# A change to a kernel

A Trainium2 kernel in Tile. Each change is traced through the code before it is run; then its result is given, and at the end why.

## The inputs

From the reference program:

~~~python
D_MODEL = 1024
BATCH = 1
SEQ = 1024
DEPTH = 1
HEAD_DIM = 64
MIX_WIDTH = D_MODEL
A_HEADS = MIX_WIDTH // (2 * HEAD_DIM)
A_KV_HEADS = max(1, A_HEADS // 4)
B_HEADS = MIX_WIDTH // HEAD_DIM - A_HEADS
A_WIDTH = A_HEADS * HEAD_DIM
A_KV_WIDTH = A_KV_HEADS * HEAD_DIM
B_WIDTH = B_HEADS * HEAD_DIM
IN_WIDTH = A_WIDTH + 2 * A_KV_WIDTH + 3 * B_WIDTH
IN_SPLITS = (A_WIDTH, A_WIDTH + A_KV_WIDTH, A_WIDTH + 2 * A_KV_WIDTH,
             A_WIDTH + 2 * A_KV_WIDTH + B_WIDTH, A_WIDTH + 2 * A_KV_WIDTH + 2 * B_WIDTH)
ROPE_THETA = 10000.0
GRID_W = 64
Q_BLOCK = 128
DILATED_PATTERNS = ((128, 1), (512, 4), (2048, 16))
SUBSEQ_BLOCK = 64
N_GROUPS = 4
EXPERTS_PER_GROUP = 8
N_EXPERTS = N_GROUPS * EXPERTS_PER_GROUP
TOP_K = 2
D_EXPERT = D_MODEL // 2
MOE_BLOCK = 512
EPS = 1e-6
NEG_INF = -1e30
kernel_name = "hymba_axial_gqa_longnet_hmoe_encoder"
_drawn_inputs = setup_inputs
def setup_inputs(seed: int = 0) -> dict:
    key = jax.random.key(seed)
    ks = jax.random.split(key, 20)
    f32 = jnp.float32
    def nrm(k, shape, scale):
        return jax.random.normal(k, shape, f32) * scale
    def gain(k, shape):
        return 1.0 + 0.02 * jax.random.normal(k, shape, f32)
    return {
        "x": jax.random.normal(ks[0], (BATCH, SEQ, D_MODEL), f32),
        "norm1_g": gain(ks[1], (DEPTH, D_MODEL)),
        "w_in": nrm(ks[2], (DEPTH, D_MODEL, IN_WIDTH), D_MODEL ** -0.5),
        "q_norm_g": gain(ks[3], (DEPTH, HEAD_DIM)),
        "k_norm_g": gain(ks[4], (DEPTH, HEAD_DIM)),
        "out_norm_a_g": gain(ks[5], (DEPTH, A_WIDTH)),
        "out_norm_b_g": gain(ks[6], (DEPTH, B_WIDTH)),
        "w_out": nrm(ks[7], (DEPTH, MIX_WIDTH, D_MODEL), MIX_WIDTH ** -0.5),
        "norm2_g": gain(ks[8], (DEPTH, D_MODEL)),
        "router_group_w": nrm(ks[9], (DEPTH, D_MODEL, N_GROUPS), D_MODEL ** -0.5),
        "router_group_b": nrm(ks[10], (DEPTH, N_GROUPS), 0.01),
        "router_expert_w": nrm(ks[11], (DEPTH, D_MODEL, N_EXPERTS), D_MODEL ** -0.5),
        "router_expert_b": nrm(ks[12], (DEPTH, N_EXPERTS), 0.01),
        "w_gate": nrm(ks[13], (DEPTH, N_EXPERTS, D_MODEL, D_EXPERT), D_MODEL ** -0.5),
        "w_up": nrm(ks[14], (DEPTH, N_EXPERTS, D_MODEL, D_EXPERT), D_MODEL ** -0.5),
        "w_down": nrm(ks[15], (DEPTH, N_EXPERTS, D_EXPERT, D_MODEL), D_EXPERT ** -0.5),
        "final_norm_g": gain(ks[16], (D_MODEL,)),
    }
def setup_inputs(seed=0):
    import zlib
    import numpy as np
    out = dict(_drawn_inputs(seed))
    spreads = {}
    factors = {'q_norm_g': 2.941,
     'k_norm_g': 3.447,
     'out_norm_a_g': 3.767,
     'out_norm_b_g': 3.562,
     'norm2_g': 2.99,
     'router_group_b': 4.781,
     'router_expert_b': 5.988,
     'final_norm_g': 2.862}
    for name, (base, spread) in spreads.items():
        noise = np.random.default_rng([zlib.crc32(name.encode()), seed]).standard_normal(out[name].shape)
        drawn = base * np.exp(spread * noise) if base else spread * noise
        out[name] = __import__('jax').numpy.asarray(drawn.astype(out[name].dtype))
    for name, factor in factors.items():
        out[name] = (out[name] * factor).astype(out[name].dtype)
    return out
~~~

## The kernel

This version passes the check below. Parts that the changes do not touch are left out, as marked.

~~~python
# ... lines 1 to 5 stand in the diff
from concourse import mybir
from concourse.bass import ds
from concourse._compat import with_exitstack
F32 = mybir.dt.float32
F32R = mybir.dt.float32r
BF = mybir.dt.bfloat16
I32 = mybir.dt.int32
U32 = mybir.dt.uint32
AF = mybir.ActivationFunctionType
OP = mybir.AluOpType
AX = mybir.AxisListType
P = 128
S = 1024
D = 1024
NT = S // P
HD = 64
NE = 32
FE = 512
# ... lines 24 to 42 stand in the diff
def _tables():
    p = np.arange(P)
    tok = 128 * np.arange(NT)[None, :] + p[:, None]
    def inv_freq(dim):
# ... lines 47 to 55 left out
    def add(mult):
# ... lines 57 to 69 left out
    eye = np.eye(P, dtype=np.float32)
# ... lines 71 to 79 left out
    slots = np.broadcast_to(np.arange(P, dtype=np.float32), (P, P))
    mats = np.concatenate([eye, tri, small, slots], 1)
    back = (p[None, None, :] == 4 * (p % 32)[:, None, None] + np.arange(4)[None, :, None]).astype(np.float32)
    return {"tab_a": tab_a, "tab_b": tab_b, "masks": masks.astype(np.float32), "mats": mats, "back": back}
def _dram(t, offset, ap):
    return bass.AP(tensor=t.tensor, offset=t.offset + offset, ap=ap)
def _all(t, n, offset=0):
    return _dram(t, offset, [[0, P], [1, n]])
def _tokens(t, j):
    return t[0, P * j:P * j + P]
@with_exitstack
def tile_encoder(ctx, tc, I, out):
    nc = tc.nc
    V, A, G, T = nc.vector, nc.scalar, nc.gpsimd, nc.tensor
    def act(o, i, f=AF.Copy, **kw):
        A.activation(o, i, f, **kw)
    def rstd(o, ss, n):
        G.tensor_scalar(o, ss, 1.0 / n, EPS, op0=OP.mult, op1=OP.add)
        return G.tensor_tensor(o, o, small[:, 36:36 + o.shape[1]], op=OP.pow).ins
    def split(hi, lo, src, eng=None):
        act(hi, src)
        (eng or V).tensor_tensor(lo, src, hi, op=OP.subtract)
    const = ctx.enter_context(tc.tile_pool(name="const", bufs=1))
    dram = ctx.enter_context(tc.tile_pool(name="dram", bufs=1, space=bass.MemoryType.DRAM))
    psum = {}
    def banks_for(stack, **bufs):
        psum.clear()
# ... lines 107 to 113 stand in the diff
    A.dma_start(mats, I["mats"])
    eye, tri, small, slots = mats[:, 0:128], mats[:, 128:256], mats[:, 256:320], mats[:, 320:448]
    eyer = const.tile([P, P], F32R, name="eyer")
    V.tensor_copy(eyer, eye)
    trib = const.tile([P, P], BF, name="trib")
    V.tensor_copy(trib, tri)
    oneb = const.tile([P, P], BF, name="oneb")
# ... lines 121 to 123 left out
    bv_d = dram.tile([2, S, 512], F32, name="bv_d")
    xn_d = dram.tile([S, D], F32, name="xn_d")
    y_d = dram.tile([S, D], F32, name="y_d")
    slot_d = [dram.tile([MAXC * NE, 2], I32, name=f"slot_d{i}") for i in range(4)]
    more_d = dram.tile([256, 4], I32, name="more_d")
    count = const.tile([1, 1], I32, name="count")
    proj = ctx.enter_context(tc.tile_pool(name="proj", bufs=1))
    q_a = proj.tile([P, NT, 512], F32, name="q_a")
# ... lines 132 to 138 stand in the diff
    u_lo = [inp.tile([P, 8, P], F32R, name=f"ul{j}") for j in range(NT)]
    tab_b = inp.tile([P, NT, 128], F32, name="tab_b")
    tab_q = inp.tile([P, NT, 128], F32, name="tab_q")
    kst = att.enter_context(tc.tile_pool(name="kst", bufs=2))
# ... lines 143 to 146 left out
    def load_chunk(n):
        w_raw[n] = []
        for kk in range(4):
            raw = inp2.tile([P, 2, 256], F32, name="raw", bufs=5)
# ... lines 151 to 153 left out
    def split_chunk(n):
        w_in[n] = []
        for kk in range(4):
            wh = inp2.tile([P, 2, 256], F32R, name="wih", bufs=6)
            wl = inp2.tile([P, 2, 256], F32R, name="wil", bufs=6)
# ... lines 159 to 185 left out
    def job(n, jp):
        ps = bank("ip", [P, 2, 256])
        for k in range(8):
            wh, wl = (w[:, k % 2] for w in w_in[n][k // 2])
# ... lines 190 to 195 left out
        what, c0, _ = chunks[n]
# ... lines 197 to 223 left out
    def run(g):
        for _ in g:
            pass
# ... lines 227 to 234 left out
        st = tmp.tile([P, NT, 2, HD], F32R, name="k_st", bufs=1)
# ... lines 236 to 245 left out
        qh = qst.tile([P, NT, 2, HD], F32R, name="q_st", bufs=1)
# ... lines 247 to 260 left out
    first = ExitStack()
    f1 = first.enter_context(tc.tile_pool(name="f1", bufs=1))
    f2 = first.enter_context(tc.tile_pool(name="f2", bufs=2))
    tab_k = f1.tile([P, NT, 128], F32, name="tab_k")
    kv_a = f1.tile([P, NT, 256], F32, name="kv_a")
    g1 = f1.tile([P, D], F32, name="g1")
    rows_x = {}
    def first_sums(j):
        x = f2.tile([P, D], F32, name="x", bufs=3)
        nc.sync.dma_start(x, _tokens(I["x"], j))
        ss = f2.tile([P, 2], F32, name="ss", bufs=3)
        junk = f2.tile([P, D], BF, name="junk", bufs=1)
        act(junk, x, AF.Square, accum_out=ss[:, 0:1])
# ... lines 274 to 283 left out
    for j in range(NT):
        x, ss, _ = rows_x[j]
# ... lines 286 to 315 left out
    def prepare_keys():
        for g in range(2):
            k2, k1 = yield from keys(kv_a[:, :, 64 * g:64 * g + 64], kst, f1)
            v = kst.tile([P, NT, P], F32R, name="v_st")
            split(v[:, :, 0:64], v[:, :, 64:128], kv_a[:, :, 128 + 64 * g:192 + 64 * g])
            kv[g] = k2, k1, v
            yield
    todo = prepare_keys()
    for jp in range(4):
        run(job(1, jp))
        for _ in range(2):
            next(todo, None)
    run(todo)
    first.close()
    def rest_of_projection():
        for n in range(2, 9):
            if n not in w_raw:
                load_chunk(n)
            split_chunk(n)
            if n + 1 < 9:
                load_chunk(n + 1)
            for jp in range(4):
                yield from job(n, jp)
# ... lines 339 to 349 left out
        act(p, s, AF.Exp, scale=0.125)
# ... lines 351 to 353 left out
    def attend(n, stages, steps, ahead, pace):
# ... lines 355 to 367 left out
        for h in range(n):
            coming = [stage(d - 1 - a, h + 1 + a) for a in range(d) if h + 1 + a < n]
            for front, back in steps(h, state.pop(h)):
                front()
                waiting.append(back)
# ... lines 373 to 382 left out
        for back in waiting:
# ... lines 384 to 404 left out
    def steps_a(h, state):
# ... lines 406 to 408 left out
        for b in range(2):
# ... lines 410 to 425 left out
            def back(kt, b=b, st=st):
# ... lines 427 to 439 left out
                    r = pp.tile([P, 4], F32, name="rden")
# ... lines 441 to 446 left out
    side = rest_of_projection()
    due = 0.0
    while side is not None:
        next(turns, None)
        due += RATE
        while due >= 1:
            due -= 1
            if next(side, side) is side:
                side = None
                break
    part.update(pl=SH_P2, s=SH_S2)
# ... lines 458 to 483 stand in the diff
        G.memset(t[64:66].bitcast(F32), 1.0)
    G.memset(v_w[:, :, 64:65].bitcast(F32), 1.0)
    G.memset(v_c[:, :, :, 64:65].bitcast(F32), 1.0)
    def load_v(h, what):
        for part in range(2 if h < 8 else 0):
            to, hs = slice(65 * part, 65 * part + 64), slice(64 * h, 64 * h + 64)
            if what == "w":
                nc.sync.dma_start(v_w[:, :, to].bitcast(F32), bv_d[part, :, hs].rearrange("(j p) c -> p j c", p=P))
# ... lines 492 to 499 left out
    def prepare_b(h, _):
# ... lines 501 to 514 left out
        junk = qst2.tile([P, 256], F32, name="junk", bufs=1)
        for c in range(4):
# ... lines 517 to 519 left out
            for t in range(2):
                V.tensor_tensor_reduce(junk, ps[:, t], mask_c[:, t], 1.0, NEG, op0=OP.add, op1=OP.max,
                                       accum_out=mc[:, c, t:t + 1])
            yield
        return k2, q2, mc
    def finish_b(h, state):
# ... lines 526 to 530 left out
        junk = qst2.tile([P, 256], F32, name="junk", bufs=1)
# ... lines 532 to 540 left out
        for j0 in range(0, NT, 2):
# ... lines 542 to 545 left out
            for t in range(2):
                w = 0 if j0 + t == 0 else 3 if j0 + t == NT - 1 else 1
                V.tensor_tensor_reduce(junk, ps[:, t], mask_w[:, w], 1.0, NEG, op0=OP.add, op1=OP.max,
                                       accum_out=mw[:, j0 + t:j0 + t + 1])
            yield
        t = qst2.tile([P, NT], F32, name="negm")
        V.tensor_tensor(m, m, mw, op=OP.max)
# ... lines 553 to 558 left out
    def steps_b(h, state):
        k2, k1, q2, q1 = state
        st = {}
# ... lines 562 to 579 left out
        def back_c(c):
# ... lines 581 to 586 left out
            for t in range(2):
                ts = slice(256 * t, 256 * t + 256)
                T.matmul(po[0:65, cc], v_c[:, c, t, 0:65], ph[:, ts], start=(cc == 0 and t == 0), stop=False,
                         skip_group_check=True)
# ... lines 591 to 594 left out
        def front_w(j0):
            if j0 == NT - 2:
                load_v(h + 1, "c")
            ps = bank("b", [P, 2, 256])
            for t in range(2):
                j, w0 = j0 + t, _window(j0 + t)
                T.matmul(ps[:, t], k2[:, P * j:P * j + P], q2[:, w0:w0 + 256], start=True, stop=False)
# ... lines 602 to 607 stand in the diff
            for t in range(2):
                j, w0 = j0 + t, _window(j0 + t)
                first, b0, nb = groups[j // 3]
                if j == first:
                    st["pw"] = bank("ip", [P, 512])
                po = st["pw"]
                end = j in (2, 5, 7)
                ts, os = slice(256 * t, 256 * t + 256), slice(w0 - b0, w0 - b0 + 256)
                T.matmul(po[0:65, os], v_w[:, j, 0:65], ph[:, ts], start=(j == first), stop=False, skip_group_check=True)
                T.matmul(po[0:64, os], v_w[:, j, 65:129], ph[:, ts], start=False, stop=False, skip_group_check=True)
                T.matmul(po[0:65, os], v_w[:, j, 0:65], pl[:, ts], start=False, stop=end, skip_group_check=True)
                if end:
# ... lines 620 to 633 stand in the diff
    for _ in turns:
        next(side, None)
    att.close()
    outb = ctx.enter_context(tc.tile_pool(name="outb", bufs=1))
    h_b = outb.tile([P, NT, 512], F32, name="h_b")
    wr = outb.tile([P, 8, 36], F32, name="wr")
    nc.sync.dma_start(wr[:, :, 0:4], I["router_group_w"][0].rearrange("(k p) n -> p k n", p=P))
    nc.sync.dma_start(wr[:, :, 4:36], I["router_expert_w"][0].rearrange("(k p) n -> p k n", p=P))
    gk = outb.tile([P, 8], F32, name="gk")
    nc.sync.dma_start(gk, I["norm2_g"][0].rearrange("(k p) -> p k", p=P))
    G.tensor_tensor(wr, wr, gk[:, :, None].to_broadcast([P, 8, 36]), op=OP.mult)
    br = outb.tile([P, 36], F32, name="br")
    nc.sync.dma_start(br[:, 0:4], _all(I["router_group_b"], 4))
    nc.sync.dma_start(br[:, 4:36], _all(I["router_expert_b"], 32))
    raw_a = ctx.enter_context(tc.tile_pool(name="raw_a", bufs=RA))
    wo = ExitStack()
    wop = wo.enter_context(tc.tile_pool(name="wo", bufs=4))
    wk = wo.enter_context(tc.tile_pool(name="wk", bufs=2))
    w_out, raws = [], {}
    wka = ExitStack()
    wk_a = wka.enter_context(tc.tile_pool(name="wk_a", bufs=2))
    g_o = [pool.tile([P, 512], F32, name=f"g_o{i}", bufs=1) for i, pool in enumerate((wk_a, wk))]
# ... lines 656 to 672 stand in the diff
        for k in range(4):
            T.transpose(ps[:, k], on[:, P * k:P * k + P], eye)
        split(o_hi, o_lo, ps)
        return o_hi, o_lo
    def half_product(i, o, ps, b):
        for k in range(4):
            wh, wl = w_out[4 * i + k]
            for n, (lhs, rhs) in enumerate(((o[0], wh), (o[0], wl), (o[1], wh))):
                T.matmul(ps, lhs[:, k], rhs[:, 512 * b:512 * b + 512], start=(k == 0 and n == 0),
                         stop=(k == 3 and n == 2))
            yield
    def first_half():
        for k in range(2):
            load_out(k)
        A.dma_start(g_o[0], _all(I["out_norm_a_g"], 512))
        A.dma_start(g_o[1], _all(I["out_norm_b_g"], 512))
# ... lines 689 to 695 stand in the diff
            x = [wk_a.tile([P, 512], F32, name="x2") for _ in range(2)]
            for b in range(2):
                G.dma_start(x[b], _tokens(I["x"], j)[:, 512 * b:512 * b + 512])
            now = o
            if j + 1 < NT:
                o = turned(q_a[:, j + 1], 0, "x")
            yield
            for b, h in enumerate((q_a, h_b)):
# ... lines 704 to 712 stand in the diff
        while due >= 1:
# ... lines 714 to 722 stand in the diff
        freed += [t[:, 2 * i:2 * i + 2] for t in (q_a, h_b)] + ([o_b[i]] if i else [])
    NU = RA + RC + len(freed) + RB
    def raw_unit():
        nraw[0] += 1
# ... lines 727 to 738 stand in the diff
            rows = slice(P * (i // 2 * 2), P * (i // 2 * 2 + 2))
        else:
            t, to, rows = I["w_down"][0], raw, slice(P * (i - 8), P * (i - 7))
        if isinstance(e, int):
# ... lines 743 to 793 stand in the diff
                bs = slice(512 * b, 512 * b + 512)
                V.scalar_tensor_tensor(xn[:, bs], h[b], ss[:, 7:8], g2[:, bs], op0=OP.mult, op1=OP.mult)
# ... lines 796 to 810 stand in the diff
            lg = wo2.tile([P, 4 + 4 + 32], F32, name="lg")
            V.memset(lg[:, 4:8], NEG)
            for a, b in ((0, 4), (4, 36)):
                V.scalar_tensor_tensor(lg[:, 2 * a:b + a], ps[:, a:b], ss[:, 7:8], br[:, a:b], op0=OP.mult, op1=OP.add)
            top = wo2.tile([P, 8], F32, name="top")
            at = wo2.tile([P, 8], U32, name="at")
# ... lines 817 to 828 left out
            top2 = wo2.tile([P, 8], F32, name="top2")
            at2 = wo2.tile([P, 8], U32, name="at2")
            V.max(top2, le)
            V.max_index(at2, top2, le)
            V.tensor_copy(r[:, 4:6], at2[:, 0:2])
            oh = wo2.tile([P, 2, NE], F32, name="oh")
            for k in range(2):
# ... lines 836 to 841 stand in the diff
            V.tensor_tensor(cum, cum, ob, op=OP.add)
            V.reciprocal(r[:, 2:3], r[:, 1:2])
            V.tensor_tensor(r[:, 7:8], top2[:, 1:2], top2[:, 0:1], op=OP.subtract)
            act(r[:, 6:7], r[:, 7:8], AF.Exp)
            V.tensor_scalar(r[:, 7:8], r[:, 6:7], 1.0, None, op0=OP.add)
            V.reciprocal(r[:, 7:8], r[:, 7:8])
# ... lines 848 to 853 stand in the diff
                                       accum_out=r[:, 12 + k:13 + k])
                put = wo2.tile([P, P], F32, name="put")
                (V if j >= JV else G).tensor_scalar(put, slots, r[:, 12 + k:13 + k], None, op0=OP.is_equal)
# ... lines 857 to 870 stand in the diff
                G.indirect_dma_start(out=slot_d[2 * (j % 2) + k][:, :],
                                     out_offset=bass.IndirectOffsetOnAxis(ap=idx[:, k:k + 1], axis=0),
# ... lines 873 to 907 stand in the diff
        full = lst.tile([P, 2], F32, name="full")
        fullb = lst.tile([P, 2], BF, name="fullb")
        n1 = lst.tile([P, 1], F32, name="n1")
        V.tensor_copy(n1, pn[:, 0:1])
        V.tensor_tensor(full, n1.to_broadcast([P, 2]), small[:, 32:34], op=OP.is_gt)
        V.tensor_copy(fullb, full)
        pn = bank("a", [P, 8])
        T.matmul(pn[:, 0:2], trib, fullb, start=True, stop=False, skip_group_check=True)
# ... lines 916 to 922 left out
        V.scalar_tensor_tensor(mrow, full, 0.0, far.to_broadcast([P, 2]), op0=OP.is_equal, op1=OP.mult)
# ... lines 924 to 927 left out
        for b in range(2):
            V.tensor_copy(ment[:, b, 0:1], small[:, 32 + b:33 + b])
            V.tensor_copy(ment[:, b, 1:2], small[:, 34:35])
            G.indirect_dma_start(out=more_d[:, :], out_offset=bass.IndirectOffsetOnAxis(ap=mi[:, b:b + 1], axis=0),
                                 in_=ment[:, b], in_offset=None, bounds_check=255, oob_is_err=False)
    def merged(t, n):
        rows = ex.tile([P, n], I32, name="rows", bufs=1)
        gate = ex.tile([P, n], F32, name="gate", bufs=1)
        V.tensor_reduce(rows, t.rearrange("p t n f -> p n f t")[:, :, 0], axis=AX.X, op=OP.min)
# ... lines 937 to 945 stand in the diff
        wl = wpart.tile([P, D], F32R, name="wl", bufs=WL)
        split(wh, wl, raw)
        return wh, wl
    def rows_in(xg):
        st = {"g": bank("b", [P, 512]), "u": bank("c", [P, 512])}
        for b in range(2):
            st["x", b] = bank("a", [P, 4, P])
            for k in range(4):
                T.transpose(st["x", b][:, k], xg[:, (4 * b + k) * P:(4 * b + k + 1) * P], eye)
        return st
    def rows_split(st, b):
        st[b] = [ex.tile([P, 4, P], F32R, name=f"x_{n}{b}", bufs=1) for n in ("hi", "lo")]
        split(*st[b], st["x", b])
    def gate_up(st, u):
        for n in range(8):
            wh, wl = parts(u[n])
            x_hi, x_lo = st[n // 4]
            for i, (lhs, rhs) in enumerate(((x_hi, wh), (x_lo, wh), (x_hi, wl))):
                for a in range(2):
                    k = 2 * (n // 2) + a
                    T.matmul(st["gu"[n % 2]], lhs[:, k % 4], rhs[:, 512 * a:512 * a + 512],
                             start=(k == 0 and i == 0), stop=(k == 7 and i == 2))
            yield
    def hidden(st):
        sg = ex.tile([P, FE], F32, name="sg", bufs=1)
# ... lines 971 to 977 stand in the diff
        h_hi = ex.tile([P, 4, P], F32R, name="h_hi", bufs=1)
        h_lo = ex.tile([P, 4, P], F32R, name="h_lo", bufs=1)
        split(h_hi, h_lo, ps)
        yield
        py = [bank("d", [P, 512]) for _ in range(2)]
        for k in range(4):
            w = parts(u(k))
            for i, (lhs, n) in enumerate(((h_hi, 0), (h_lo, 0), (h_hi, 1))):
                for b in range(2):
# ... lines 987 to 1022 stand in the diff
        nc.sync.dma_start(at, more_d[ds(i, 1)])
        eng = (mybir.EngineType.SP, mybir.EngineType.Pool)
        first = nc.values_load(at[0:1, 0:1], engines=eng, min_val=0, max_val=MAXC - P,
                               skip_runtime_bounds_check_because="counted")
        e = nc.values_load(at[0:1, 1:2], engines=eng, min_val=0, max_val=NE - 1,
                           skip_runtime_bounds_check_because="counted")
        u = [load_unit(e, i) for i in range(12)]
# ... lines 1030 to 1052 stand in the diff
def kernel(**inputs):
    import concourse.bacc as bacc
    from concourse.bass_utils import run_bass_kernel_spmd
    nc = bacc.Bacc("TRN2", target_bir_lowering=False, num_devices=1)
    arrays = {n: np.ascontiguousarray(inputs[n]) for n in _INS}
    arrays.update(_tables())
    I = {}
    feed = {}
    for n, a in arrays.items():
        feed[f"in_{n}"] = a
        I[n] = nc.dram_tensor(f"in_{n}", a.shape, mybir.dt.from_np(a.dtype), kind="ExternalInput").ap()
# ... lines 1064 to 1068 left out
~~~

## The check

Each version is built for the chip and then run in the instruction-level simulator with its race detector on. The run must end, and the outputs must be finite and agree with the reference within bounds. A version can fail by a data race, a semaphore race, a deadlock, NaN or inf, wrong values, a read of memory that it has not written, or a refusal by the build. The simulator fills memory that was never written with NaN and refuses most reads of bytes that still belong to an earlier tile. Tile gives a tile its slot at its first write; tiles of one tag take their slots in the order in which the code first writes them, while other ready work may be reordered; a deadlock over slots is found when the kernel is built.

## Change 1, to the kernel above

~~~diff
--- before.py
+++ after.py
@@ -1,5 +1,6 @@
 import math
 from contextlib import ExitStack
+import itertools
 import numpy as np
 import concourse.bass as bass
 import concourse.tile as tile
@@ -24,19 +25,21 @@
 EPS = 1e-6
 NEG = -1e30
 FAR = 1 << 20
-RATE = 2.2
-NX = 4
-IDLE = 4
+RATE = 2.3
+NX = 3
+LATE = 1
+IDLE = 3
 SH_P, SH_P2, SH_S2 = 0.3, 0.2, 0.9
-R0, R1 = 2, 15
-WL = 3
 JV = 6
-RATE_O = 0.85
+WH, WL, RB = 2, 2, 8
+MID = 2
+RATE_O = 1.0
 RA = 1
-RC = 19
+RC = 21
 KR = 5
-PAT = (1, 0, 1, 1, 1, 1, 1, 0)
-RB = 8
+ON_G = (0, 3)
+PAT = (0, 1, 0, 1, 1, 1, 1, 1)
+PATL = (0, 2, 2, 2, 0, 0, 0, 0)
 MAXC = 1024
 def _window(j):
     return min(max(128 * j - 64, 0), S - 256)
@@ -107,7 +110,10 @@
         pool = stack.enter_context(tc.tile_pool(name="psum", bufs=1, space=bass.MemoryType.PSUM))
         for tag, n in bufs.items():
             psum[tag] = (pool, n)
+    turn = itertools.cycle(("i0", "i1"))
+    names = {}
     def bank(tag, shape, dt=F32, name=None):
+        tag = next(turn) if tag == "ip" else names.get(tag, tag)
         pool, n = psum[tag]
         return pool.tile(shape, dt, tag=tag, name=name or f"ps_{tag}", bufs=n)
     mats = const.tile([P, 448], F32, name="mats")
@@ -132,7 +138,7 @@
     att = ExitStack()
     inx = ExitStack()
     mixers = ExitStack()
-    banks_for(mixers, ip=2, x=3, b=2, d=1)
+    banks_for(mixers, i0=1, i1=1, x=3, b=2, d=1)
     inp = inx.enter_context(tc.tile_pool(name="inp", bufs=1, side="right"))
     inp2 = inx.enter_context(tc.tile_pool(name="inp2", bufs=3, side="right"))
     u_hi = [inp.tile([P, 8, P], F32R, name=f"uh{j}") for j in range(NT)]
@@ -458,26 +464,30 @@
     inx.close()
     obp = ctx.enter_context(tc.tile_pool(name="obp", bufs=1, side="right"))
     o_b = [obp.tile([P, 2, 512], F32, name=f"o_b{i}") for i in range(4)]
+    NQ = 3 * HD + 2
+    sizes = [D] * 9 + [2 * NT * NQ, NT * NQ + 4 * P]
+    keep = ExitStack()
+    def spot(i):
+        return tc.tile_pool(name=f"spot{i}", bufs=1, side="right")
+    pools = [keep.enter_context(spot(i)) for i in range(len(sizes))]
+    k_st, *pairs, q20 = [pools[i].tile([P, n], F32R, name=f"keep{i}") for i, n in enumerate(sizes[:-1])]
+    q1b = pools[-1].tile([P, NT * NQ], F32R, name="q1b")
+    back_m = pools[-1].tile([P, 4, P], F32, name="back")
+    k2s = {2: pairs[0], 0: pairs[2], 1: pairs[5]}
+    q2s = {2: pairs[1], 0: pairs[3], 1: pairs[6]}
+    k1s = [t[0:66] for t in (pairs[4], pairs[7])]
+    k_st = k_st.rearrange("p (t f) -> p t f", t=NT)
+    q_st = {i: t.rearrange("p (t f) -> p t f", t=NT) for i, t in
+            ((2, q20[:, 0:NT * NQ]), (0, q20[:, NT * NQ:2 * NT * NQ]), (1, q1b))}
+    final = {}
     attb = ExitStack()
     mcon = attb.enter_context(tc.tile_pool(name="mcon", bufs=1, side="right"))
-    def stays(shape, name, dt=F32R):
-        return mcon.tile(shape, dt, name=name)
-    q_st, k2s, q2s = {}, {}, {}
-    for i in (2, 0, 1):
-        q_st[i] = stays([P, NT, 3 * HD + 2], f"q_st{i}")
-        if i == 0:
-            k_st = stays([P, NT, 2 * HD], "k_st")
-            k2s[2], q2s[2] = stays([P, S], "k2_2"), stays([P, S], "q2_2")
-    back_m = stays([P, 4, P], "back", F32)
-    for i in (0, 1):
-        k2s[i], q2s[i] = stays([P, S], f"k2_{i}"), stays([P, S], f"q2_{i}")
     qst2 = attb.enter_context(tc.tile_pool(name="qst2", bufs=2, side="right"))
     pp2 = attb.enter_context(tc.tile_pool(name="pp2", bufs=2, side="right"))
     masks = mcon.tile([P, 6, 256], F32, name="masks")
     mask_c, mask_w = masks[:, 0:2], masks[:, 2:6]
     own = small[:, 60:64]
     groups = {0: (0, 0, 448), 1: (3, 320, 512), 2: (6, 704, 320)}
-    k1s = [mcon.tile([66, S], F32R, name=f"k1_{i}") for i in range(2)]
     v_w = mcon.tile([P, NT, 129], F32R, name="v_w")
     v_c = mcon.tile([P, 4, 2, 129], F32R, name="v_c")
     for t in k1s:
@@ -602,6 +612,15 @@
                 T.matmul(ps[:, t], k1[:, P * j:P * j + P], q1[:, w0:w0 + 256], start=False, stop=True)
             w = 0 if j0 == 0 else 2 if j0 == NT - 2 else 1
             st["w", j0] = masked(ps, mask_w[:, w:w + 2])
+        def divided(b):
+            ps, o = bank("ip", [P, 4, P]), st["o"]
+            for i in range(4):
+                T.transpose(ps[:, i, 0:65], o[:, 512 * b + P * i:512 * b + P * i + P], eye[0:65, 0:65])
+            r = pp2.tile([P, 4], F32, name="rden")
+            V.reciprocal(r, ps[:, :, 64])
+            for i in range(2):
+                V.tensor_tensor(o_b[2 * b + i][:, :, 64 * h:64 * h + 64], ps[:, 2 * i:2 * i + 2, 0:64],
+                                           r[:, 2 * i:2 * i + 2, None].to_broadcast([P, 2, HD]), op=OP.mult)
         def back_w(j0):
             ph, pl = st["w", j0]
             o = st["o"]
@@ -620,14 +639,7 @@
                     V.tensor_tensor(o[:, b0:b0 + nb], o[:, b0:b0 + nb], po[0:65, 0:nb], op=OP.add)
             if j0 == NT - 2:
                 for b in range(2):
-                    ps = bank("ip", [P, 4, P])
-                    for i in range(4):
-                        T.transpose(ps[:, i, 0:65], o[:, 512 * b + P * i:512 * b + P * i + P], eye[0:65, 0:65])
-                    r = pp2.tile([P, 4], F32, name="rden")
-                    V.reciprocal(r, ps[:, :, 64])
-                    for i in range(2):
-                        V.tensor_tensor(o_b[2 * b + i][:, :, 64 * h:64 * h + 64], ps[:, 2 * i:2 * i + 2, 0:64],
-                                        r[:, 2 * i:2 * i + 2, None].to_broadcast([P, 2, HD]), op=OP.mult)
+                    divided(b)
         return [(lambda c=c: front_c(c), lambda c=c: back_c(c)) for c in range(4)] + \
             [(lambda j=j: front_w(j), lambda j=j: back_w(j)) for j in range(0, NT, 2)]
     side = attend(8, [prepare_b, finish_b], steps_b, 2, 3)
@@ -656,17 +668,17 @@
     def load_out(k, raw=None):
         raws[k] = raw if raw is not None else raw_a.tile([P, D], F32, name="raw")
         nc.sync.dma_start(raws[k], I["w_out"][0, P * k:P * k + P])
-    def split_out(k):
+    def split_out(k, eng=None):
         wh = wop.tile([P, D], F32R, name="woh")
         wl = wop.tile([P, D], F32R, name="wol")
-        split(wh, wl, raws[k])
+        split(wh, wl, raws[k], eng)
         w_out.append((wh, wl))
     def turned(o, i, tag):
         on = wk.tile([P, 512], F32, name="on", bufs=1)
         ss = wk.tile([P, 2], F32, name="ss2")
         act(on, o, AF.Square, accum_out=ss[:, 0:1])
         rstd(ss[:, 1:2], ss[:, 0:1], 512)
-        V.scalar_tensor_tensor(on, o, ss[:, 1:2], g_o[i], op0=OP.mult, op1=OP.mult)
+        final["on"] = V.scalar_tensor_tensor(on, o, ss[:, 1:2], g_o[i], op0=OP.mult, op1=OP.mult).ins
         o_hi = wk.tile([P, 4, P], F32R, name="o_hi")
         o_lo = wk.tile([P, 4, P], F32R, name="o_lo")
         ps = bank(tag, [P, 4, P])
@@ -689,7 +701,8 @@
         yield
         for k in range(4):
             split_out(k)
-            load_out(2 + k)
+            if k < 3:
+                load_out(2 + k)
             yield
         o = turned(q_a[:, 0], 0, "x")
         for j in range(NT):
@@ -704,9 +717,8 @@
                 ps = bank("d", [P, 512])
                 yield from half_product(0, now, ps, b)
                 V.tensor_tensor(h[:, j], ps, x[b], op=OP.add)
-        for k in range(4, 6):
-            split_out(k)
-            yield
+        split_out(4)
+        yield
     more, due = first_half(), 0.0
     for _ in side:
         due += RATE_O
@@ -714,9 +726,11 @@
             due -= 1
             next(more, None)
     run(more)
+    names.update(a="b", b="x", c="d", d="i1", s="i0")
+    first_mixed = turned(o_b[0][:, 0], 1, "a")
     wka.close()
     attb.close()
-    mixers.close()
+    keep.close()
     nraw = [-1]
     freed = []
     for i in range(4):
@@ -727,12 +741,12 @@
         n = nraw[0] % NU
         if n < RC:
             return raw_cs[n]
-        if n < RC + RA:
+        if n < RC + 11:
+            return freed[n - RC].rearrange("p a f -> p (a f)")
+        if n < RC + RA + 11:
             return raw_a.tile([P, D], F32, name="raw")
-        if n < RC + RA + 11:
-            return freed[n - RC - RA].rearrange("p a f -> p (a f)")
         return raw_b.tile([P, D], F32, name="rawb")
-    def load_unit(e, i):
+    def load_unit(e, i, eng=nc.sync):
         raw = raw_unit()
         if i < 8:
             t, to = I[("w_gate", "w_up")[i % 2]][0], raw.rearrange("p (a f) -> p a f", a=2)
@@ -743,51 +757,62 @@
             t = t[e, rows]
         else:
             t = t[ds(e, 1), rows].rearrange("o r f -> (o r) f")
-        nc.sync.dma_start(to, t.rearrange("(a p) f -> p a f", p=P) if i < 8 else t)
+        eng.dma_start(to, t.rearrange("(a p) f -> p a f", p=P) if i < 8 else t)
         return raw
     order = []
     for e in range(NE + 1):
         for i in range(8):
             if e < NE:
                 order.append((e, i))
-            for _ in range(PAT[i]):
-                k = sum(PAT[:i]) + _
+            pat = PATL if e == NE - 1 else PAT
+            for _ in range(pat[i]):
+                k = sum(pat[:i]) + _
                 if e and k >= 1 and k < 5:
                     order.append((e - 1, 7 + k))
     units = {}
-    def load_until(n):
+    def load_until(n, eng=nc.sync):
         for e, i in order[len(units):n]:
-            units[e, i] = load_unit(e, i)
+            units[e, i] = load_unit(e, i, eng)
+    early = {}
+    for i, n in enumerate(sizes):
+        pool = ctx.enter_context(spot(i))
+        early[i] = [pool.tile([P, D], F32, name=f"unit{i}_{k}") for k in range(n // D)]
+        if n % D:
+            pool.tile([P, n % D], F32, name=f"rest{i}")
+    early = [early[i][k] for i, k in ((9, 0), (0, 0), (1, 0), (2, 0), (9, 1), (9, 2), (3, 0), (4, 0), (5, 0), (10, 0),
+                                      (10, 1), (6, 0), (7, 0), (8, 0))]
     lst = ctx.enter_context(tc.tile_pool(name="lst", bufs=1, side="right"))
+    ents = lst.tile([P, 6 * NT], I32, name="ents")
     raw_c = ctx.enter_context(tc.tile_pool(name="raw_c", bufs=1, side="right"))
-    raw_cs = [raw_c.tile([P, D], F32, name=f"rawc{i}") for i in range(RC)]
-    raw_cs = raw_cs[R0:R1] + raw_cs[:R0] + raw_cs[R1:]
-    for k in range(6, 8):
-        load_out(k, raw_cs[k - 6])
-    for k in range(6, 8):
-        split_out(k)
+    raw_cs = early + [raw_c.tile([P, D], F32, name=f"rawc{i}") for i in range(RC - len(early))]
+    for k in range(5, 8):
+        load_out(k, raw_cs[k - 5])
+    with tc.issue_after(final["on"]):
+        for k in range(5, 8):
+            split_out(k)
     with tc.tile_pool(name="rt", bufs=1, side="right") as rt, \
-            tc.tile_pool(name="wo2", bufs=2, side="right") as wo2, ExitStack() as st:
-        banks_for(st, a=2, b=3, c=1, d=1, s=1)
+            tc.tile_pool(name="wo2", bufs=2, side="right") as wo2:
         g2 = rt.tile([P, D], F32, name="g2")
         G.dma_start(g2, _all(I["norm2_g"], D))
         cum = rt.tile([P, NE], BF, name="cum")
         V.memset(cum, 0.0)
         iota = small[:, 0:32]
-        tiles, stores = {}, []
+        tiles, news, stores, routes = {}, {}, [], []
         def mixed(j):
             tiles[j] = turned(o_b[j // 2][:, j % 2], 1, "a")
-        def projected(j):
+        def projected(j, b):
             o = tiles[j]
-            ss = wo2.tile([P, 8], F32, name="ss3")
             h = (q_a[:, j], h_b[:, j])
-            xn = wo2.tile([P, D], F32, name="xn")
-            for b in range(2):
-                bs = slice(512 * b, 512 * b + 512)
-                ps = bank("b", [P, 512])
-                run(half_product(1, o, ps, b))
-                V.tensor_tensor(h[b], ps, h[b], op=OP.add)
-                act(xn[:, bs], h[b], AF.Square, accum_out=ss[:, 4 + b:5 + b])
+            if b == 0:
+                news[j] = wo2.tile([P, 8], F32, name="ss3"), wo2.tile([P, D], F32, name="xn")
+            ss, xn = news[j]
+            bs = slice(512 * b, 512 * b + 512)
+            ps = bank("b", [P, 512])
+            run(half_product(1, o, ps, b))
+            V.tensor_tensor(h[b], ps, h[b], op=OP.add)
+            act(xn[:, bs], h[b], AF.Square, accum_out=ss[:, 4 + b:5 + b])
+            if b == 0:
+                return
             V.tensor_tensor(ss[:, 6:7], ss[:, 4:5], ss[:, 5:6], op=OP.add)
             rstd(ss[:, 7:8], ss[:, 6:7], D)
             for b in range(2):
@@ -796,15 +821,16 @@
             stores.append(nc.sync.dma_start(xn_d[P * j:P * j + P], xn).ins)
             for b in range(2):
                 nc.sync.dma_start(y_d[P * j:P * j + P, 512 * b:512 * b + 512], h[b])
-            tiles[j] = h, ss
         def routed(j):
-            h, ss = tiles[j]
+            h = (q_a[:, j], h_b[:, j])
             xt = wo2.tile([P, 8, P], F32, name="xt", bufs=1)
             for b in range(2):
                 ps = bank("a", [P, 4, P])
                 for k in range(4):
                     T.transpose(ps[:, k], h[b][:, k * P:k * P + P], eye)
                 act(xt[:, 4 * b:4 * b + 4], ps)
+                yield
+            ss = news[j][0]
             ps = bank("c", [P, 36])
             for k in range(8):
                 T.matmul(ps, xt[:, k], wr[:, k], start=(k == 0), stop=(k == 7))
@@ -836,6 +862,7 @@
                 V.tensor_scalar(oh[:, k], iota, r[:, 4 + k:5 + k], None, op0=OP.is_equal)
             ob = wo2.tile([P, NE], BF, name="ohb")
             V.tensor_tensor(ob, oh[:, 0], oh[:, 1], op=OP.add)
+            yield
             pc = bank("d", [P, NE])
             T.matmul(pc, trib, ob, start=True, stop=False)
             T.matmul(pc, oneb, cum, start=False, stop=True)
@@ -848,6 +875,7 @@
             V.tensor_tensor(r[:, 8:9], r[:, 7:8], r[:, 2:3], op=OP.mult)
             V.tensor_tensor(r[:, 9:10], r[:, 8:9], r[:, 6:7], op=OP.mult)
             V.tensor_scalar(r[:, 10:11], small[:, 35:36], -1.0, float(S - P * j), op0=OP.mult, op1=OP.add)
+            puts = []
             for k in range(2):
                 tmp = wo2.tile([P, NE], F32, name="tmp")
                 V.scalar_tensor_tensor(tmp, pc, 1.0, oh[:, k], op0=OP.mult, op1=OP.mult,
@@ -857,14 +885,17 @@
                 what = wo2.tile([P, 2, NE], F32, name="what")
                 for n, col in enumerate((10, 8 + k)):
                     (V if j >= JV else G).tensor_scalar(what[:, n], oh[:, k], r[:, col:col + 1], None, op0=OP.mult)
-                T.matmul(first_at, put, what.rearrange("p a b -> p (a b)"), start=(j == 0 and k == 0),
-                         stop=(j == NT - 1 and k == 1), skip_group_check=True)
-            ent = lst.tile([P, 2, 2], I32, name="ent", bufs=NT)
-            idx = lst.tile([P, 2], I32, name="idx", bufs=NT)
+                puts.append((put, what))
+            ent, idx = ents[:, 4 * j:4 * j + 4].rearrange("p (k f) -> p k f", k=2), ents[:, 32 + 2 * j:34 + 2 * j]
             G.tensor_scalar(ent[:, :, 0], small[:, 35:36].to_broadcast([P, 2]), float(P * j), None, op0=OP.add)
             G.tensor_copy(ent.bitcast(F32)[:, :, 1], r[:, 8:10])
             V.scalar_tensor_tensor(idx, r[:, 12:14], float(NE), r[:, 4:6], op0=OP.mult, op1=OP.add)
             tiles[j] = ent, idx
+            yield
+            for k, (put, what) in enumerate(puts):
+                T.matmul(first_at, put, what.rearrange("p a b -> p (a b)"), start=(j == 0 and k == 0),
+                         stop=(j == NT - 1 and k == 1), skip_group_check=True)
+            yield
         def listed(j):
             ent, idx = tiles[j]
             for k in range(2):
@@ -873,35 +904,55 @@
                                      in_=ent[:, k], in_offset=None)
         load_until(RC)
         first_at = bank("s", [P, 2 * NE])
-        mixed(0)
-        for j in range(NT):
-            if j + 1 < NT:
-                mixed(j + 1)
-            if j + 1 == NT:
-                routed(j - 1)
-            projected(j)
-            if 0 < j < NT - 1:
-                routed(j - 1)
-            if j and j % 2 == 0:
-                load_until(RC + RA + 3 * j // 2 - 1)
+        with tc.manual_schedule(engines={mybir.EngineType.PE}):
+            tiles[0] = first_mixed
+            for j in range(NT):
+                routes.append(routed(j))
+                projected(j, 0)
+                if j:
+                    next(routes[j - 1])
+                    next(routes[j - 1])
+                if (MID == 0 or j == 0) and j + 1 < NT:
+                    mixed(j + 1)
+                if MID != 2 and j > 1:
+                    next(routes[j - 2])
+                projected(j, 1)
+                if MID == 2 and j > 1:
+                    next(routes[j - 2])
+                if j + 1 < NT:
+                    if MID and j:
+                        mixed(j + 1)
+                else:
+                    next(routes[j])
+                if j:
+                    next(routes[j - 1])
+                if j > 1:
+                    next(routes[j - 2])
+                if j and j % 2 == 0:
+                    load_until(RC + 3 * j // 2 - 1)
+            for j, n in ((NT - 1, 2), (NT - 2, 2), (NT - 1, 2)):
+                for _ in range(n):
+                    next(routes[j])
         x_g = o_b[0].rearrange("p a f -> p (a f)")
         G.memset(x_g, 0.0)
         wo.close()
         raw_b = ctx.enter_context(tc.tile_pool(name="raw_b", bufs=RB))
-        routed(NT - 1)
         load_until(NU - NX)
-        with tc.issue_after(stores[NT - 1]):
-            load_until(NU)
+        if not LATE:
+            with tc.issue_after(stores[NT - 1]):
+                load_until(NU)
         rows = lst.tile([P, NE], I32, name="rows")
         gate = lst.tile([P, NE], F32, name="gate")
         V.tensor_scalar(rows, first_at[:, 0:NE], -1.0, float(S), op0=OP.mult, op1=OP.add)
         V.tensor_copy(gate, first_at[:, NE:2 * NE])
         cum4 = lst.tile([P, 4, NE], BF, name="cum4")
         V.tensor_copy(cum4, cum[:, None, :].to_broadcast([P, 4, NE]))
+    mixers.close()
+    names.clear()
     moe = ExitStack()
     banks_for(moe, a=2, b=2, c=2, d=2)
     ex = moe.enter_context(tc.tile_pool(name="ex", bufs=2))
-    wpart = moe.enter_context(tc.tile_pool(name="wpart", bufs=3))
+    wpart = moe.enter_context(tc.tile_pool(name="wpart", bufs=WH))
     def list_blocks():
         pn = bank("a", [P, 8])
         T.matmul(pn[:, 0:1], cum4.rearrange("p a b -> p (a b)"), oneb[:, 0:1], start=True, stop=True)
@@ -937,9 +988,9 @@
         V.tensor_reduce(gate, t.bitcast(F32).rearrange("p t n f -> p n f t")[:, :, 1], axis=AX.X, op=OP.max)
         return rows, gate
     def load_rows(rows):
-        G.indirect_dma_start(out=x_g, out_offset=None, in_=xn_d[:, :],
-                             in_offset=bass.IndirectOffsetOnAxis(ap=rows, axis=0),
-                             bounds_check=S - 1, oob_is_err=False)
+        gathers.append(G.indirect_dma_start(out=x_g, out_offset=None, in_=xn_d[:, :],
+                                            in_offset=bass.IndirectOffsetOnAxis(ap=rows, axis=0),
+                                            bounds_check=S - 1, oob_is_err=False).ins)
         return x_g
     def parts(raw):
         wh = wpart.tile([P, D], F32R, name="wh")
@@ -971,7 +1022,7 @@
         act(sg, st["g"], AF.Silu)
         V.tensor_tensor(sg, sg, st["u"], op=OP.mult)
         return sg
-    def down(sg, rows, gate, u):
+    def down(sg, rows, gate, u, last=None):
         ps = bank("a", [P, 4, P])
         for k in range(4):
             T.transpose(ps[:, k], sg[:, P * k:P * k + P], eye)
@@ -987,36 +1038,86 @@
                     T.matmul(py[b], lhs[:, k], w[n][:, 512 * b:512 * b + 512],
                              start=(k == 0 and i == 0), stop=(k == 3 and i == 2))
             yield
+        if last is not None:
+            last += py
+            return
         y = ex.tile([P, D], F32, name="y", bufs=1)
         for b in range(2):
             act(y[:, 512 * b:512 * b + 512], py[b], scale=gate)
-        G.indirect_dma_start(out=y_d[:, :], out_offset=bass.IndirectOffsetOnAxis(ap=rows, axis=0),
-                             in_=y, in_offset=None, bounds_check=S - 1, oob_is_err=False, compute_op=OP.add)
+        add_rows(rows, y)
         yield
+    def add_rows(rows, y):
+        final["y"] = G.indirect_dma_start(
+            out=y_d[:, :], out_offset=bass.IndirectOffsetOnAxis(ap=rows, axis=0),
+            in_=y, in_offset=None, bounds_check=S - 1, oob_is_err=False, compute_op=OP.add).ins
+    def norm_sum(j, ya):
+        act(junk, ya, AF.Square, accum_out=ss4[:, j, 0:1])
+        rstd(ss4[:, j, 2:3], ss4[:, j, 0:1], D)
+    def norm_out(j, ya, eng):
+        if eng is G:
+            act(ya, ya, scale=ss4[:, j, 2:3])
+            G.tensor_tensor(ya, ya, gf, op=OP.mult)
+        else:
+            V.scalar_tensor_tensor(ya, ya, ss4[:, j, 2:3], gf, op0=OP.mult, op1=OP.mult)
+        nc.sync.dma_start(_tokens(out, j), ya)
     with tc.manual_schedule(engines={mybir.EngineType.PE}):
-        before, st = iter(()), rows_in(load_rows(rows[:, 0:1]))
+        py, gathers = [], []
+        before, xg = iter(()), load_rows(rows[:, 0:1])
+        with tc.issue_after(gathers[0]):
+            load_until(NU, G)
+            for e in range(NT):
+                listed(e)
+        st = rows_in(xg)
         rows_split(st, 0)
         for e in range(NE):
             load_until(max(20 + 12 * e, NU))
             u = [units.get((e, i)) for i in range(8)]
             rows_split(st, 1)
             for n, _ in enumerate(gate_up(st, u)):
-                for _ in range(PAT[n]):
+                for _ in range((PATL if e == NE - 1 else PAT)[n]):
                     next(before, None)
                 if n == KR and e + 1 < NE:
                     coming = rows_in(load_rows(rows[:, e + 1:e + 2]))
                     rows_split(coming, 0)
             run(before)
-            if e < NT:
-                listed(e)
             if e == NT:
                 list_blocks()
-            before = down(hidden(st), rows[:, e:e + 1], gate[:, e:e + 1], lambda k, e=e: units[e, 8 + k])
+            before = down(hidden(st), rows[:, e:e + 1], gate[:, e:e + 1], lambda k, e=e: units[e, 8 + k],
+                          py if e == NE - 1 else None)
             st = coming
         load_until(len(order))
+        gf = raw_unit()
+        with tc.issue_after(final["y"]):
+            G.dma_start(gf, _all(I["final_norm_g"], D))
+        *yas, junk, few = [raw_unit() for _ in range(NT + 2)]
+        ss4, rj = few[:, 0:32].rearrange("p (t n) -> p t n", t=NT), few[:, 32:40]
+        for j in range(NT):
+            nc.sync.dma_start(yas[j], y_d[P * j:P * j + P])
         run(before)
-    gf = raw_unit()
-    nc.sync.dma_start(gf, _all(I["final_norm_g"], D))
+        put, y_hi = [wpart.tile([P, D], F32R, name="wh") for _ in range(2)]
+        y_lo = wpart.tile([P, D], F32R, name="wl", bufs=WL)
+        G.tensor_copy(rj[:, 0:1], rows[:, NE - 1:NE])
+        for j in range(NT):
+            if j:
+                G.tensor_scalar(rj[:, j:j + 1], rj[:, 0:1], float(-P * j), None, op0=OP.add)
+            G.tensor_scalar(put[:, P * j:P * j + P], slots, rj[:, j:j + 1], None, op0=OP.is_equal)
+        for b in range(2):
+            bs = slice(512 * b, 512 * b + 512)
+            act(y_hi[:, bs], py[b], scale=gate[:, NE - 1:NE])
+            V.scalar_tensor_tensor(y_lo[:, bs], py[b], gate[:, NE - 1:NE], y_hi[:, bs], op0=OP.mult, op1=OP.subtract)
+        def summed(j):
+            for b in range(2):
+                bs = slice(512 * b, 512 * b + 512)
+                ps = bank("bc"[b], [P, 512])
+                for i, t in enumerate((y_hi, y_lo)):
+                    T.matmul(ps, put[:, P * j:P * j + P], t[:, bs], start=(i == 0), stop=(i == 1))
+                V.tensor_tensor(yas[j][:, bs], ps, yas[j][:, bs], op=OP.add)
+        summed(0)
+        for j in range(NT):
+            norm_sum(j, yas[j])
+            if j + 1 < NT:
+                summed(j + 1)
+            norm_out(j, yas[j], G if j in ON_G else V)
     n = nc.values_load(count[0:1, 0:1], min_val=0, max_val=224, skip_runtime_bounds_check_because="counted")
     with tc.For_i(0, n, 1) as i:
         at = ex.tile([1, 4], I32, name="at")
@@ -1030,23 +1131,23 @@
         some = ex.tile([P, 4, 1, 2], I32, name="some", bufs=1)
         for i, t in enumerate(slot_d):
             G.dma_start(some[:, i], t.rearrange("(s e) f -> s e f", e=NE)[ds(first, P), ds(e, 1)])
+        last_rows = rows[:, NE - 1:NE]
         rows, gate = merged(some, 1)
         st = rows_in(load_rows(rows[:, 0:1]))
         for b in range(2):
             rows_split(st, b)
         run(gate_up(st, u))
         run(down(hidden(st), rows[:, 0:1], gate[:, 0:1], lambda k: u[8 + k]))
+        y = ex.tile([P, D], F32, name="y", bufs=1)
+        V.tensor_tensor(y, y_hi, y_lo, op=OP.add)
+        add_rows(last_rows, y)
+        V.tensor_scalar(y_hi, y_hi, 0.0, None, op0=OP.mult)
+        V.tensor_scalar(y_lo, y_lo, 0.0, None, op0=OP.mult)
+        for j in range(NT):
+            nc.sync.dma_start(yas[j], y_d[P * j:P * j + P])
+            norm_sum(j, yas[j])
+            norm_out(j, yas[j], V)
     moe.close()
-    with tc.tile_pool(name="fin", bufs=8) as fin:
-        for j in range(NT):
-            ya = fin.tile([P, D], F32, name="ya")
-            yb = fin.tile([P, D], BF, name="yb", bufs=1)
-            nc.sync.dma_start(ya, y_d[P * j:P * j + P])
-            ss = fin.tile([P, 2], F32, name="ss4")
-            act(yb, ya, AF.Square, accum_out=ss[:, 0:1])
-            rstd(ss[:, 1:2], ss[:, 0:1], D)
-            V.scalar_tensor_tensor(ya, ya, ss[:, 1:2], gf, op0=OP.mult, op1=OP.mult)
-            nc.sync.dma_start(_tokens(out, j), ya)
 _INS = ["x", "norm1_g", "w_in", "q_norm_g", "k_norm_g", "out_norm_a_g", "out_norm_b_g", "w_out", "norm2_g",
         "router_group_w", "router_group_b", "router_expert_w", "router_expert_b", "w_gate", "w_up", "w_down",
         "final_norm_g"]
~~~

### Trace

1. Diff hunks in order.
- Constants: RC 19→21, NX 3, WH=WL=2, new PAT and PATL, MID=2, LATE=1.
- PSUM: "ip" becomes tags i0 and i1 taken alternately, 8 banks in all; `names` renames tags.
- Attention B storage moves from `mcon` to eleven `spot` pools.
- `divided` is lifted out. w_out pieces 5–7 now go through raw_cs.
- Raw units: raw_cs, then freed, then raw_a, then raw_b. Fourteen raw_cs tiles lie in reopened spot pools.
- The routing phase becomes generators under manual PE order, on renamed mixer banks.
- MoE: three loads and all `listed` calls follow the first gather on G. The last expert's output stays in PSUM, is sent to the token rows by a matmul and is added by `V.tensor_tensor`.
- The final norm moves before the overflow loop and is repeated inside it.

2. Spot sizes. `sizes` is nine of 1024, then 3104 (2·8·194), then 1552+512=2064. `k_st, *pairs, q20` unpacks ten tiles, so pairs is 0..7, and indices 0–7 are each used once. `k_st` at t=8 has f=128=2·HD, and the q_st views are 8·194. `t[0:66]` keeps k1 at 66 partitions, and the memset of rows 64–65 starts at partition 64. On reopening, 3104 gives three tiles plus 32 and 2064 gives two plus 16. With nine more that is 14, as the `early` list names. The shapes agree.

3. Pool order. `attb.close()` precedes `keep.close()`, and both lie above obp on the right, so the closing is last in, first out. `first_mixed = turned(...)` uses g_o[1], which belongs to `wk`, and is traced before `wka.close()`. The reused bytes belong to tiles Tile knows, so the new first writes wait on releases.

4. Could strict i0/i1 alternation block? `st["pw"]` lives over j=0..2, 3..5 and 6..7. Two other "ip" tiles allocated inside such a life would send the second to pw's own bank. In print, `front_w` takes "b", `back_w` takes one pw per group, and `divided` takes ip only after the last group ends. The banks of prepare_b, finish_b and back_c are left out, so this stays a small residual risk.

5. Renaming: a→b(2), b→x(3), c→d(1), d→i1(1), s→i0(1). Lookup is single level, so "c" gives tag d and "d" gives i1. `first_at` sits alone in i0, since no printed "ip" request follows the update. Its matmuls, with start only at j=0,k=0, share that bank with no other group. `mixers.close()` comes after `rows` and `gate` read it.

6. Generator order. `routed` has five yields: two transpose halves (s1, s2), logits (s3), prefix (s4), first_at (s5).
- j=0: projected 0, mixed(1), projected 1.
- j=1: s1,s2(0); mixed(2); s3(0).
- j=2: s1,s2(1); s4(0); mixed(3); s3(1); s5(0).
- j=7: s1,s2(6); s4(5); s1(7); s3(6); s5(5).
- The tail gives s2,s3(7); s4,s5(6); s4,s5(7).
Every route reaches s5, and the s4 segments that read and update `cum` run 0..7 in order.

7. Slots there. `put` and `what` have two buffers; s4(r) makes two and s5(r) reads them before s4(r+1). `oh` lives for at most two routes. ss3 of j is last read in s3(j), before projected(j+2,0). At j=7, is xt (bufs=1) a cycle? s1(7) only transposes into a "b" bank on PE. Its ACT copy waits for xt(6), and s3(6) is the next PE work and needs only xt(6), already filled. PE does not wait on that copy before s3(6), so no cycle forms.

8. Freed units. At j=2 `load_until(RC+2)` takes q_a and h_b 0:2, and s1,s2 of 0 and 1 are already traced. At j=4, five freed units: tokens 2,3 and o_b[1], whose `mixed` calls are done. j=6 takes 4,5 and o_b[2]. The remaining three follow the loop. `NU`=1+21+11+8=41; units 38–40 land in raw_b through G without a cast.

9. Unit order. For e=31 PATL gives k=0,1 at i=1, k=2,3 at i=2 and k=4,5 at i=3, so (30,8..11) are listed. For e=32 PAT lists (31,8..11), 384 units in all. `down` yields once, four times, then once: six, which equals both pattern sums. At iteration e the loads reach index 12e+19 and overwrite 12e−22 at the highest. Expert e−2's down pieces begin at 12e−12, and (e−3,11) at 12e−18, so nothing pending is overwritten.

10. End tiles. 384 mod 41 = 15: gf is slot 15, yas 16–23, junk 24, few 25. These are raw_cs 15–20 and freed 0–4, last loaded as units 343–353, whose readers are finished. The overflow loop's twelve units start at 395 mod 41 = 26 and take 26–37. They collide with none of these, nor with `x_g`, which is o_b[0].

11. Last expert. `last += py` extends the outer list in place; both "d" banks stay held. `put[s,t]` is 1 where t = row−128j, and as lhsT it sends slots to tokens. Empty slots hold row 1024, giving 128 at j=7, which matches no column. y_lo reads one PSUM input (py) and one SBUF input. G reads SBUF only (`rows`, `slots`, rj). `summed` uses banks "b" and "c", two each. The yas loads are traced after expert 30's add, and `final["y"]` is that add.

12. Is wpart short inside the loop? y_hi holds one of two "wh" slots and y_lo one of two "wl". put's last read precedes the loop, so `parts` has one slot of each. One tile at a time is enough, since each is released after its matmuls. `last_rows` is bound before `rows` is rebound. The first trip adds y_hi+y_lo to y_d, then zeroes both, so later trips add zero. The reload of yas follows add_rows on y_d, a tracked tile. The Trainium skill's DMA page says an accumulating DMA must wait on earlier access to the same bytes; both accesses go through y_d, which Tile orders.

13. Space. In the MoE phase raw_cs grows by 8192+192 bytes, while wpart loses one wh and one wl (8192). The per-token ent/idx tiles become one tile of the same or smaller total. The routing phase grows by roughly 8.4 KB against an untotalled remainder, since not all pools are printed.

14. Weighing: no printed line yields a fault. The riskiest new accesses are the end tiles reused from raw slots, closed by the 15–25 against 26–37 count, and the alternate "ip" banks, where unseen lines leave some doubt. The forecast is a pass, with a slot deadlock or lack of space as the remaining risks.

Verdict before the run: it passes the check (chance of passing: 79 in 100).

### Result

The version passed the check.

## Why change 1 passed

A near version was refused by the build:

~~~text
ValueError: I-15121: Engine Pool is invalid for TensorScalarPtr instruction. Must be DVE. A scalar_tensor_tensor runs only on the Vector engine (DVE), and the compiler refuses the program. Use nc.vector.scalar_tensor_tensor
  line 1184, in kernel: tile_encoder(tc, I, out)
  line 1137, in tile_encoder: norm_out(j, yas[j], G if j in ON_G else V, sums[j] if j in ON_T else None)
  line 1069, in norm_out: eng.scalar_tensor_tensor(ya[:, bs], ya[:, bs] if ps is None else ps[b], ss4[:, j, 2:3], gf[:, bs],
~~~

From that version to this one (the hunks that bear on the fault; 17 others are left out):

~~~diff
--- before.py
+++ after.py
@@ -26,22 +26,19 @@
 NEG = -1e30
 FAR = 1 << 20
-RATE = 2.2
-NX = 2
+RATE = 2.3
+NX = 3
 LATE = 1
-IDLE = 4
+IDLE = 3
 SH_P, SH_P2, SH_S2 = 0.3, 0.2, 0.9
-WL = 3
 JV = 6
-FP = 3
-RB2 = 1
+WH, WL, RB = 2, 2, 8
 MID = 2
-RATE_O = 0.85
+RATE_O = 1.0
 RA = 1
-RC = 20
+RC = 21
 KR = 5
-ON_G = (1, 3, 5)
-ON_T = ()
+ON_G = (0, 3)
 PAT = (0, 1, 0, 1, 1, 1, 1, 1)
-RB = 6
+PATL = (0, 2, 2, 2, 0, 0, 0, 0)
 MAXC = 1024
 def _window(j):
@@ -1054,19 +1048,16 @@
         yield
     def add_rows(rows, y):
-        G.indirect_dma_start(out=y_d[:, :], out_offset=bass.IndirectOffsetOnAxis(ap=rows, axis=0),
-                             in_=y, in_offset=None, bounds_check=S - 1, oob_is_err=False, compute_op=OP.add)
-    def norm_sum(j, ya, ps=None):
-        if ps is None:
-            act(junk, ya, AF.Square, accum_out=ss4[:, j, 0:1])
+        final["y"] = G.indirect_dma_start(
+            out=y_d[:, :], out_offset=bass.IndirectOffsetOnAxis(ap=rows, axis=0),
+            in_=y, in_offset=None, bounds_check=S - 1, oob_is_err=False, compute_op=OP.add).ins
+    def norm_sum(j, ya):
+        act(junk, ya, AF.Square, accum_out=ss4[:, j, 0:1])
+        rstd(ss4[:, j, 2:3], ss4[:, j, 0:1], D)
+    def norm_out(j, ya, eng):
+        if eng is G:
+            act(ya, ya, scale=ss4[:, j, 2:3])
+            G.tensor_tensor(ya, ya, gf, op=OP.mult)
         else:
-            for b in range(2):
-                act(junk[:, 512 * b:512 * b + 512], ps[b], AF.Square, accum_out=ss4[:, j, b:b + 1])
-            V.tensor_tensor(ss4[:, j, 0:1], ss4[:, j, 0:1], ss4[:, j, 1:2], op=OP.add)
-        rstd(ss4[:, j, 2:3], ss4[:, j, 0:1], D)
-    def norm_out(j, ya, eng, ps=None):
-        for b in range(1 if ps is None else 2):
-            bs = slice(0, D) if ps is None else slice(512 * b, 512 * b + 512)
-            eng.scalar_tensor_tensor(ya[:, bs], ya[:, bs] if ps is None else ps[b], ss4[:, j, 2:3], gf[:, bs],
-                                     op0=OP.mult, op1=OP.mult)
+            V.scalar_tensor_tensor(ya, ya, ss4[:, j, 2:3], gf, op0=OP.mult, op1=OP.mult)
         nc.sync.dma_start(_tokens(out, j), ya)
     with tc.manual_schedule(engines={mybir.EngineType.PE}):
@@ -1114,26 +1106,17 @@
             act(y_hi[:, bs], py[b], scale=gate[:, NE - 1:NE])
             V.scalar_tensor_tensor(y_lo[:, bs], py[b], gate[:, NE - 1:NE], y_hi[:, bs], op0=OP.mult, op1=OP.subtract)
-        sums = {}
-        def kept(j):
-            sums[j] = [bank("a" if j in ON_T else "bc"[b], [P, 512]) for b in range(2)]
-            if j in ON_T:
-                for b in range(2):
-                    T.matmul(sums[j][b], eye, yas[j][:, 512 * b:512 * b + 512], start=True, stop=False)
         def summed(j):
             for b in range(2):
                 bs = slice(512 * b, 512 * b + 512)
+                ps = bank("bc"[b], [P, 512])
                 for i, t in enumerate((y_hi, y_lo)):
-                    T.matmul(sums[j][b], put[:, P * j:P * j + P], t[:, bs], start=(i == 0 and j not in ON_T),
-                             stop=(i == 1))
-                if j not in ON_T:
-                    V.tensor_tensor(yas[j][:, bs], sums[j][b], yas[j][:, bs], op=OP.add)
-        kept(0)
+                    T.matmul(ps, put[:, P * j:P * j + P], t[:, bs], start=(i == 0), stop=(i == 1))
+                V.tensor_tensor(yas[j][:, bs], ps, yas[j][:, bs], op=OP.add)
         summed(0)
         for j in range(NT):
-            norm_sum(j, yas[j], sums[j] if j in ON_T else None)
+            norm_sum(j, yas[j])
             if j + 1 < NT:
-                kept(j + 1)
                 summed(j + 1)
-            norm_out(j, yas[j], G if j in ON_G else V, sums[j] if j in ON_T else None)
+            norm_out(j, yas[j], G if j in ON_G else V)
     n = nc.values_load(count[0:1, 0:1], min_val=0, max_val=224, skip_runtime_bounds_check_because="counted")
     with tc.For_i(0, n, 1) as i:
~~~

The place that could most easily have failed is the gain step of the final norm for tiles handed to Pool. `norm_out(j, yas[j], G if j in ON_G else V)` runs with `ON_G = (0, 3)`. Its G branch is two instructions: `act(ya, ya, scale=ss4[:, j, 2:3])` on ScalarE, then `G.tensor_tensor(ya, ya, gf, op=OP.mult)`. Both G inputs are SBUF tiles, and the GPSIMD skill page describes `tensor_tensor` as running there. The fused form stays on V.

The near version had `eng.scalar_tensor_tensor(...)` with `ON_G = (1, 3, 5)` and `ON_T = ()`, so j=1 was the first tile to put the fused form on G. The build refused it: "A scalar_tensor_tensor runs only on the Vector engine (DVE)". That rule comes from the message. The message's opening, "Engine Pool is invalid for TensorScalarPtr instruction", is no ban on pointer scalars on Pool: `G.tensor_scalar(put[:, P * j:P * j + P], slots, rj[:, j:j + 1], ...)` stands in the passing version. In the kernel before the change the final norm used `V.scalar_tensor_tensor`, so the engine itself protected it.

The tiles are also held apart: `gf`, `yas`, `junk` and `few` are slots 15 to 25, and the overflow loop's units are 26 to 37.

The trace in hindsight. The forecast was right. Steps 9 and 10, on slot reuse, and 5 to 7, on banks and generator order, carry most of it. The recounts agree: `NU` 41, 384 mod 41 = 15, 395 mod 41 = 26, fourteen early tiles, six yields.

A gap remains: step 11 lists Pool's operands as "`rows`, `slots`, rj" and never examines `G.tensor_tensor(ya, ya, gf, op=OP.mult)` or which engine may run `scalar_tensor_tensor`, the point where the near version was refused.

Step 4 rested on left-out bank requests and step 13 on an untotalled space sum. The pass settles both doubts for the build and the simulator; a chip run is not run.

To carry over. When a change picks an instruction's engine through a variable, check that instruction's legality on every engine the variable can take. Here `scalar_tensor_tensor` is Vector only, while a scaled `act` followed by a Pool `tensor_tensor` on SBUF builds.
